# Scan stage: order of the GLA decay work on the GpSimd and Scalar queues within each chunk step

A Trainium2 kernel in raw Bass, reviewed for correctness before it was run.

## The reference

~~~python
import jax, jax.numpy as jnp
from jax import lax
import numpy as np
D_MODEL = 1024
BATCH = 1
SEQ = 128
DEPTH = 1
DEC_BATCH = 1
DEC_SEQ = 2048
PAST_LEN = 128
GRID_W = 64
N_DIR = 2
D_MIX = D_MODEL
NORM_EPS = 1e-6
D_LRU = D_MIX // 4
LRU_BLOCKS = 4
LRU_BW = D_LRU // LRU_BLOCKS
CONV_W = 4
LRU_C = 8.0
D_RW = 3 * D_MIX // 8
RW_HD = 64
RW_HEADS = D_RW // RW_HD
RW_R_W = 64
RW_R_A = 64
RW_R_G = 128
RW_GN_EPS = 64e-5
D_GLA = D_MIX - D_LRU - D_RW
GLA_HEADS = 4
GLA_DV = D_GLA // GLA_HEADS
GLA_DK = GLA_DV // 2
D_GLA_K = GLA_HEADS * GLA_DK
GLA_R = 16
GLA_TAU = 16.0
GLA_CHUNK = 64
RW_COLS = 3 * D_RW + 2 * RW_R_W + 2 * RW_R_A + RW_R_G
GLA_COLS = 2 * D_GLA_K + 2 * D_GLA + N_DIR * GLA_R
N_IN = 2 * D_LRU + RW_COLS + GLA_COLS
N_EXPERTS = 16
D_EXPERT = 1024
EC_FACTOR = 2
kernel_name = 'hybrid_lru_rwkv7_gla_ec_moe_diffusion_step'
def _split(x, sizes):
    return jnp.split(x, np.cumsum(sizes)[:-1].tolist(), axis=-1)
def _rmsnorm(x, g):
    xf = x.astype(jnp.float32)
    y = xf * lax.rsqrt(jnp.mean(xf * xf, axis=-1, keepdims=True) + NORM_EPS)
    return (y * g.astype(jnp.float32)).astype(x.dtype)
def _bidir_shared(z):
    return jnp.stack([z, jnp.flip(z, 1)], 0)
def _bidir_split(z):
    return jnp.stack([z[:, :, 0], jnp.flip(z[:, :, 1], 1)], 0)
def _merge_dirs(o):
    return o[0] + jnp.flip(o[1], 1)
def _to_colmajor(z):
    B, L, C = z.shape
    rows = L // GRID_W
    return z.reshape(B, rows, GRID_W, C).transpose(0, 2, 1, 3).reshape(B, L, C)
def _from_colmajor(z):
    B, L, C = z.shape
    rows = L // GRID_W
    return z.reshape(B, GRID_W, rows, C).transpose(0, 2, 1, 3).reshape(B, L, C)
def _lin_combine(e1, e2):
    a1, b1 = e1
    a2, b2 = e2
    return a1 * a2, a2 * b1 + b2
def _rglru(xl, yl, p, h0):
    B, L, C = xl.shape
    f32 = jnp.float32
    pad = (CONV_W // 2, CONV_W - 1 - CONV_W // 2)
    xc = lax.conv_general_dilated(xl, p['lru_conv_w'][:, None, :], window_strides=(1,), padding=[pad],
                                  dimension_numbers=('NWC', 'WIO', 'NWC'), feature_group_count=C) + p['lru_conv_b']
    xs = _bidir_shared(xc)
    xb = xs.reshape(N_DIR, B, L, LRU_BLOCKS, LRU_BW)
    r = jax.nn.sigmoid(jnp.einsum('dblni,dnij->dblnj', xb, p['lru_wa']).reshape(N_DIR, B, L, C) + p['lru_ba'][:, None, None, :])
    i = jax.nn.sigmoid(jnp.einsum('dblni,dnij->dblnj', xb, p['lru_wx']).reshape(N_DIR, B, L, C) + p['lru_bx'][:, None, None, :])
    log_a = -LRU_C * r.astype(f32) * jax.nn.softplus(-p['lru_lambda'].astype(f32))[:, None, None, :]
    a = jnp.exp(log_a)
    u = jnp.sqrt(-jnp.expm1(2.0 * log_a)) * (i * xs).astype(f32)
    a_cum, u_cum = lax.associative_scan(_lin_combine, (a, u), axis=2)
    h = a_cum * jnp.moveaxis(h0.astype(f32), 1, 0)[:, :, None, :] + u_cum
    out = _merge_dirs(h) * jax.nn.gelu(yl.astype(f32))
    return out.astype(xl.dtype), jnp.moveaxis(h[:, :, -1], 0, 1)
def _rwkv7(cols, p, S0):
    B, L, _ = cols.shape
    f32 = jnp.float32
    prev = jnp.pad(cols, ((0, 0), (1, 0), (0, 0)))[:, :-1]
    nxt = jnp.pad(cols, ((0, 0), (0, 1), (0, 0)))[:, 1:]
    xs = cols + p['rw_mu'][0] * (prev - cols) + p['rw_mu'][1] * (nxt - cols)
    r, k, v, wd, ad, gd = _split(xs, (D_RW, D_RW, D_RW, N_DIR * RW_R_W, N_DIR * RW_R_A, RW_R_G))
    wd = wd.reshape(B, L, N_DIR, RW_R_W)
    ad = ad.reshape(B, L, N_DIR, RW_R_A)
    w_log = -jax.nn.softplus(-(p['rw_w0'] + jnp.einsum('bldr,drc->bldc', jnp.tanh(wd), p['rw_w2'])).astype(f32)) - 0.5
    decay = jnp.exp(-jnp.exp(w_log))
    a = jax.nn.sigmoid((p['rw_a0'] + jnp.einsum('bldr,drc->bldc', ad, p['rw_a2'])).astype(f32))
    g = jax.nn.sigmoid(gd) @ p['rw_g2']
    heads = lambda z: z.reshape(z.shape[:-1] + (RW_HEADS, RW_HD))
    r, k, v = r.astype(f32), k.astype(f32), v.astype(f32)
    kk = heads(k * p['rw_kk'])
    kk = kk * lax.rsqrt(jnp.sum(kk * kk, axis=-1, keepdims=True) + 1e-12)
    kd = k[:, :, None, :] * (1.0 + (a - 1.0) * p['rw_ka'])
    rh, vh, kdh = heads(r), heads(v), heads(kd)
    seq = (_bidir_shared(rh), _bidir_split(heads(decay)), _bidir_shared(kk),
           _bidir_split(heads(a)), _bidir_shared(vh), _bidir_split(kdh))
    seq = tuple(jnp.moveaxis(z, 2, 0) for z in seq)
    def step(S, inp):
        r_t, w_t, kk_t, a_t, v_t, k_t = inp
        sa = jnp.einsum('dbhij,dbhj->dbhi', S, -kk_t)
        S = S * w_t[..., None, :] + sa[..., None] * (kk_t * a_t)[..., None, :] + v_t[..., None] * k_t[..., None, :]
        return S, jnp.einsum('dbhij,dbhj->dbhi', S, r_t)
    S_fin, o = lax.scan(step, jnp.moveaxis(S0.astype(f32), 1, 0), seq)
    o = _merge_dirs(jnp.moveaxis(o, 0, 2))
    mu = jnp.mean(o, axis=-1, keepdims=True)
    var = jnp.mean(jnp.square(o - mu), axis=-1, keepdims=True)
    on = (o - mu) * lax.rsqrt(var + RW_GN_EPS) * heads(p['rw_ln_w']) + heads(p['rw_ln_b'])
    bonus = jnp.einsum('blhn,bldhn,dhn->blh', rh, kdh, p['rw_rk'])[..., None] * vh
    out = (on + bonus).reshape(B, L, D_RW) * g
    return out.astype(cols.dtype), jnp.moveaxis(S_fin, 0, 1)
def _gla(cols, p, S0):
    B, L, _ = cols.shape
    f32 = jnp.float32
    q, k, v, g, gd = _split(cols, (D_GLA_K, D_GLA_K, D_GLA, D_GLA, N_DIR * GLA_R))
    q = q.astype(f32).reshape(B, L, GLA_HEADS, GLA_DK) * (GLA_DK ** -0.5)
    k = k.astype(f32).reshape(B, L, GLA_HEADS, GLA_DK)
    v = v.astype(f32).reshape(B, L, GLA_HEADS, GLA_DV)
    la = jax.nn.log_sigmoid((jnp.einsum('bldr,drc->bldc', gd.reshape(B, L, N_DIR, GLA_R), p['gla_wg2'])
                             + p['gla_bg']).astype(f32)) / GLA_TAU
    la = la.reshape(B, L, N_DIR, GLA_HEADS, GLA_DK)
    n_chunks = L // GLA_CHUNK
    chunked = lambda z: jnp.moveaxis(z.reshape((N_DIR, B, n_chunks, GLA_CHUNK) + z.shape[3:]), 2, 0)
    seq = (chunked(_bidir_shared(q)), chunked(_bidir_shared(k)), chunked(_bidir_shared(v)), chunked(_bidir_split(la)))
    mask = jnp.tril(jnp.ones((GLA_CHUNK, GLA_CHUNK), dtype=bool))[:, :, None, None]
    def step(S, inp):
        qc, kc, vc, lac = inp
        b = jnp.cumsum(lac, axis=2)
        diff = b[:, :, :, None] - b[:, :, None, :]
        dec = jnp.exp(jnp.where(mask, diff, -jnp.inf))
        att = jnp.einsum('dbthk,dbshk,dbtshk->dbhts', qc, kc, dec)
        o = jnp.einsum('dbhts,dbshv->dbthv', att, vc) + jnp.einsum('dbthk,dbhkv->dbthv', qc * jnp.exp(b), S)
        bl = b[:, :, -1]
        S = S * jnp.exp(bl)[..., None] + jnp.einsum('dbshk,dbshv->dbhkv', kc * jnp.exp(bl[:, :, None] - b), vc)
        return S, o
    S_fin, o = lax.scan(step, jnp.moveaxis(S0.astype(f32), 1, 0), seq)
    o = jnp.moveaxis(o, 0, 2).reshape(N_DIR, B, L, GLA_HEADS, GLA_DV)
    o = _merge_dirs(o)
    o = o * lax.rsqrt(jnp.mean(o * o, axis=-1, keepdims=True) + NORM_EPS) * p['gla_norm_w']
    out = o.reshape(B, L, D_GLA) * jax.nn.silu(g.astype(f32))
    return out.astype(cols.dtype), jnp.moveaxis(S_fin, 0, 1)
def _mixers(h, p, states, grid):
    s_lru, s_rw, s_gla = states
    proj = h @ p['w_in']
    xl, yl, rw_cols, gla_cols = _split(proj, (D_LRU, D_LRU, RW_COLS, GLA_COLS))
    o_lru, n_lru = _rglru(xl, yl, p, s_lru)
    o_rw, n_rw = _rwkv7(rw_cols, p, s_rw)
    if grid:
        gla_cols = _to_colmajor(gla_cols)
    o_gla, n_gla = _gla(gla_cols, p, s_gla)
    if grid:
        o_gla = _from_colmajor(o_gla)
    out = jnp.concatenate([o_lru, o_rw, o_gla], axis=-1) @ p['w_out']
    return out, (n_lru, n_rw, n_gla)
def _expert_choice_ffn(h, p):
    B, N, D = h.shape
    cap = EC_FACTOR * N // N_EXPERTS
    probs = jax.nn.softmax((h @ p['w_router']).astype(jnp.float32), axis=-1)
    gates, idx = lax.top_k(jnp.swapaxes(probs, 1, 2), cap)
    xsel = jax.vmap(lambda hb, ib: hb[ib])(h, idx)
    hid = jax.nn.silu(jnp.einsum('becd,edf->becf', xsel, p['w_gate'])) * jnp.einsum('becd,edf->becf', xsel, p['w_up'])
    yo = jnp.einsum('becf,efd->becd', hid, p['w_down']) * gates[..., None].astype(h.dtype)
    return jax.vmap(lambda ib, yb: jnp.zeros((N, D), yb.dtype).at[ib.reshape(-1)].add(yb.reshape(-1, D)))(idx, yo)
def _layer(x, cvec, p, states, grid):
    mods = (jax.nn.silu(cvec) @ p['w_ada'] + p['b_ada'])[..., None, :]
    sh1, sc1, g1, sh2, sc2, g2 = jnp.split(mods, 6, axis=-1)
    h = _rmsnorm(x, p['norm1_g']) * (1 + sc1) + sh1
    o, new_states = _mixers(h, p, states, grid)
    x = x + g1 * o
    h = _rmsnorm(x, p['norm2_g']) * (1 + sc2) + sh2
    x = x + g2 * _expert_choice_ffn(h, p)
    return x, new_states
def setup_inputs(seed: int = 0) -> dict:
    key = jax.random.key(seed)
    ks = iter(jax.random.split(key, 48))
    f32 = jnp.float32
    nrm = lambda shape, scale: jax.random.normal(next(ks), shape, f32) * scale
    unif = lambda shape, lo, hi: jax.random.uniform(next(ks), shape, f32, lo, hi)
    u = unif((DEPTH, N_DIR, D_LRU), 0.9, 0.999)
    sig = u ** (1.0 / LRU_C)
    return {
        'x_prompt': nrm((BATCH, SEQ, D_MODEL), 1.0),
        'x_sample': nrm((DEC_BATCH, DEC_SEQ, D_MODEL), 1.0),
        'c': nrm((DEC_BATCH, D_MODEL), 1.0),
        'state_lru': nrm((DEC_BATCH, DEPTH, N_DIR, D_LRU), 0.5),
        'state_rwkv': nrm((DEC_BATCH, DEPTH, N_DIR, RW_HEADS, RW_HD, RW_HD), 0.1),
        'state_gla': nrm((DEC_BATCH, DEPTH, N_DIR, GLA_HEADS, GLA_DK, GLA_DV), 0.1),
        'c_ctx': nrm((D_MODEL,), 1.0),
        'norm1_g': 1.0 + nrm((DEPTH, D_MODEL), 0.05),
        'norm2_g': 1.0 + nrm((DEPTH, D_MODEL), 0.05),
        'w_ada': nrm((DEPTH, D_MODEL, 6 * D_MODEL), 0.5 * D_MODEL ** -0.5),
        'b_ada': nrm((DEPTH, 6 * D_MODEL), 0.05),
        'w_in': nrm((DEPTH, D_MODEL, N_IN), D_MODEL ** -0.5),
        'lru_conv_w': nrm((DEPTH, CONV_W, D_LRU), CONV_W ** -0.5),
        'lru_conv_b': nrm((DEPTH, D_LRU), 0.01),
        'lru_wa': nrm((DEPTH, N_DIR, LRU_BLOCKS, LRU_BW, LRU_BW), LRU_BW ** -0.5),
        'lru_ba': nrm((DEPTH, N_DIR, D_LRU), 0.01),
        'lru_wx': nrm((DEPTH, N_DIR, LRU_BLOCKS, LRU_BW, LRU_BW), LRU_BW ** -0.5),
        'lru_bx': nrm((DEPTH, N_DIR, D_LRU), 0.01),
        'lru_lambda': jnp.log(sig) - jnp.log1p(-sig),
        'rw_mu': unif((DEPTH, 2, RW_COLS), 0.0, 0.5),
        'rw_w0': unif((DEPTH, N_DIR, D_RW), -6.0, 1.0),
        'rw_w2': nrm((DEPTH, N_DIR, RW_R_W, D_RW), RW_R_W ** -0.5),
        'rw_a0': nrm((DEPTH, N_DIR, D_RW), 0.1),
        'rw_a2': nrm((DEPTH, N_DIR, RW_R_A, D_RW), RW_R_A ** -0.5),
        'rw_g2': nrm((DEPTH, RW_R_G, D_RW), RW_R_G ** -0.5),
        'rw_kk': 0.85 + nrm((DEPTH, D_RW), 0.05),
        'rw_ka': 1.0 + nrm((DEPTH, D_RW), 0.05),
        'rw_rk': nrm((DEPTH, N_DIR, RW_HEADS, RW_HD), 0.1),
        'rw_ln_w': 1.0 + nrm((DEPTH, D_RW), 0.05),
        'rw_ln_b': nrm((DEPTH, D_RW), 0.01),
        'gla_wg2': nrm((DEPTH, N_DIR, GLA_R, D_GLA_K), GLA_R ** -0.5),
        'gla_bg': nrm((DEPTH, N_DIR, D_GLA_K), 0.5),
        'gla_norm_w': 1.0 + nrm((DEPTH, GLA_HEADS, GLA_DV), 0.05),
        'w_out': nrm((DEPTH, D_MIX, D_MODEL), D_MIX ** -0.5),
        'w_router': nrm((DEPTH, D_MODEL, N_EXPERTS), D_MODEL ** -0.5),
        'w_gate': nrm((DEPTH, N_EXPERTS, D_MODEL, D_EXPERT), D_MODEL ** -0.5),
        'w_up': nrm((DEPTH, N_EXPERTS, D_MODEL, D_EXPERT), D_MODEL ** -0.5),
        'w_down': nrm((DEPTH, N_EXPERTS, D_EXPERT, D_MODEL), D_EXPERT ** -0.5),
        'final_norm_g': 1.0 + nrm((D_MODEL,), 0.05),
    }
def reference(x_prompt, x_sample, c, state_lru, state_rwkv, state_gla, c_ctx, norm1_g, norm2_g, w_ada, b_ada,
              w_in, lru_conv_w, lru_conv_b, lru_wa, lru_ba, lru_wx, lru_bx, lru_lambda, rw_mu, rw_w0, rw_w2,
              rw_a0, rw_a2, rw_g2, rw_kk, rw_ka, rw_rk, rw_ln_w, rw_ln_b, gla_wg2, gla_bg, gla_norm_w, w_out,
              w_router, w_gate, w_up, w_down, final_norm_g):
    def layer_params(l):
        return {'norm1_g': norm1_g[l], 'norm2_g': norm2_g[l], 'w_ada': w_ada[l], 'b_ada': b_ada[l],
                'w_in': w_in[l], 'lru_conv_w': lru_conv_w[l], 'lru_conv_b': lru_conv_b[l],
                'lru_wa': lru_wa[l], 'lru_ba': lru_ba[l], 'lru_wx': lru_wx[l], 'lru_bx': lru_bx[l],
                'lru_lambda': lru_lambda[l], 'rw_mu': rw_mu[l], 'rw_w0': rw_w0[l], 'rw_w2': rw_w2[l],
                'rw_a0': rw_a0[l], 'rw_a2': rw_a2[l], 'rw_g2': rw_g2[l], 'rw_kk': rw_kk[l], 'rw_ka': rw_ka[l],
                'rw_rk': rw_rk[l], 'rw_ln_w': rw_ln_w[l], 'rw_ln_b': rw_ln_b[l], 'gla_wg2': gla_wg2[l],
                'gla_bg': gla_bg[l], 'gla_norm_w': gla_norm_w[l], 'w_out': w_out[l], 'w_router': w_router[l],
                'w_gate': w_gate[l], 'w_up': w_up[l], 'w_down': w_down[l]}
    params = [layer_params(l) for l in range(DEPTH)]
    f32 = jnp.float32
    bp = x_prompt.shape[0]
    zero = (jnp.zeros((bp, N_DIR, D_LRU), f32),
            jnp.zeros((bp, N_DIR, RW_HEADS, RW_HD, RW_HD), f32),
            jnp.zeros((bp, N_DIR, GLA_HEADS, GLA_DK, GLA_DV), f32))
    xp = x_prompt
    ctx_states = []
    for l in range(DEPTH):
        xp, st = _layer(xp, c_ctx, params[l], zero, False)
        ctx_states.append(st)
    y_prompt = _rmsnorm(xp, final_norm_g)
    new_state_lru = jnp.stack([s[0] for s in ctx_states], axis=1).astype(x_prompt.dtype)
    new_state_rwkv = jnp.stack([s[1] for s in ctx_states], axis=1).astype(x_prompt.dtype)
    new_state_gla = jnp.stack([s[2] for s in ctx_states], axis=1).astype(x_prompt.dtype)
    xs = x_sample
    for l in range(DEPTH):
        xs, _ = _layer(xs, c, params[l], (state_lru[:, l], state_rwkv[:, l], state_gla[:, l]), True)
    y_sample = _rmsnorm(xs, final_norm_g)
    return (y_prompt, y_sample, new_state_lru, new_state_rwkv, new_state_gla)
_drawn_inputs = setup_inputs
def setup_inputs(seed=0):
    import zlib
    import numpy as np
    out = dict(_drawn_inputs(seed))
    spreads = {}
    factors = {'state_lru': 5.888,
     'state_rwkv': 8.0,
     'state_gla': 8.0,
     'norm2_g': 5.187,
     'lru_ba': 36.369,
     'lru_bx': 8.0,
     'rw_ln_w': 6.862,
     'rw_ln_b': 24.618,
     'gla_norm_w': 8.0}
    for name, (base, spread) in spreads.items():
        noise = np.random.default_rng([zlib.crc32(name.encode()), seed]).standard_normal(out[name].shape)
        drawn = base * np.exp(spread * noise) if base else spread * noise
        out[name] = __import__('jax').numpy.asarray(drawn.astype(out[name].dtype))
    for name, factor in factors.items():
        out[name] = (out[name] * factor).astype(out[name].dtype)
    return out
~~~

## The kernel before

This version passed the check below.

Parts that the change does not touch are left out, as marked.

~~~python
from contextlib import ExitStack
import numpy as np
import concourse.bass as bass
from concourse import mybir
F32 = mybir.dt.float32
F32R = mybir.dt.float32r
U32 = mybir.dt.uint32
ALU = mybir.AluOpType
ACT = mybir.ActivationFunctionType
AX = mybir.AxisListType
P = 128
D = 1024
KD = D // P
T_CTX, T_LAT = 128, 2048
T = T_CTX + T_LAT
GRID_W = 64
GRID_H = T_LAT // GRID_W
SEGS = ((0, T_CTX), (T_CTX, T_LAT))
BANK = 512
MOD_FIRST, MOD_LAST = 2 * D, 5 * D
D_LRU = 256
RW_HEADS, RW_HD = 6, 64
D_RW = RW_HEADS * RW_HD
GLA_HEADS, GLA_DK, GLA_DV = 4, 48, 96
D_GLA = GLA_HEADS * GLA_DV
D_GLA_K = GLA_HEADS * GLA_DK
GLA_R = 16
RW0 = 2 * D_LRU
RW_LORA = RW0 + 3 * D_RW
GLA0 = RW_LORA + 3 * P
N_IN = GLA0 + 2 * D_GLA_K + 2 * D_GLA + 2 * GLA_R
C = 64
NCH = T // C
NCH_CTX = T_CTX // C
LEVELS = 6
REC = 4 * C
N_EXP, D_EXP = 16, 1024
CAP_LAT, CAP_CTX = 2 * T_LAT // N_EXP, 2 * T_CTX // N_EXP
EPS = 1e-6
TOK_BLOCKS = [(b, min(BANK, T - b)) for b in range(0, T, BANK)]
class Stage:
# ... lines 42 to 50 left out
    def sb(self, name, shape, dt=F32):
        return self.stack.enter_context(self.nc.sbuf_tensor(f"{self.name}_{name}", shape, dt))
    def ps(self, name, shape=(P, BANK)):
        return self.stack.enter_context(self.nc.psum_tensor(f"{self.name}_{name}", list(shape), F32))
    def sem(self, name):
        self.sems[name] = self.nc.alloc_semaphore(name=f"{self.name}_{name}")
# ... lines 57 to 61 left out
def stage_modulation(nc, c, c_ctx, w_ada, b_ada, mods):
    NB = MOD_FIRST // BANK
# ... lines 64 to 145 left out
def project_norm(nc, x_prompt, x_sample, norm1_g, mods, ident_d, w_in, hT, vt):
    TILES = T // P
# ... lines 148 to 291 left out
GREC = 4 * C
MIX_BLOCKS = [(b, min(448, T - b)) for b in range(0, T, 448)]
MIX_COLS = ([(RW_LORA + j * P, P) for j in range(3)] + [(c, P) for c in (0, D_LRU, P, D_LRU + P)]
# ... lines 295 to 297 left out
MIX_V = GLA0 + 2 * D_GLA_K
def column_major(ap):
    return ap[:, T_CTX:T].rearrange("p (r c) -> p c r", c=GRID_W)
def project_and_prepare(nc, a, hT, mods, proj, lact, mixT, rec, v_rows, decay, gate, bonus, vt, grec):
    NB = len(MIX_BLOCKS)
    UNITS = len(MIX_COLS) * NB
    W = MIX_BLOCKS[0][1]
    OUTS, ACCS = 2, 4
    assert sorted(MIX_COLS)[0][0] == 0 and sum(w for _, w in MIX_COLS) == N_IN - D_GLA
    CT_LORA, CT_LRU, CT_RW, CT_GD, CT_QK = 0, 3, 7, 16, 17
    MB = (MOD_LAST - MOD_FIRST) // BANK
    KH = KD // 2
    MOD_HALF_AT = [1 + 3 * x // 2 for x in range(2 * MB)]
    MOD_AT = [MOD_HALF_AT[2 * q + 1] + 1 for q in range(MB)]
    NT = D_LRU // P
    LORA_AT, LORA_SLOTS = 20, 8
    LRU_N = 4 * NT
    LRU_SLOT = [27, 30, 33, 36, 40, 44, 47, 50]
    HP = D_RW // P
    RW_N, RW_AT, RW_STEP = HP * NB, 55, 3
    GP = GLA_HEADS // 2
    GLA_BLOCKS = [(0, T_CTX)] + [(t, BANK) for t in range(T_CTX, T, BANK)]
    GNB = len(GLA_BLOCKS)
    GLA_N, GLA_AT, GLA_STEP = GP * GNB, RW_AT + RW_N * RW_STEP + 1, 1
    SLOTS = GLA_AT + GLA_N * GLA_STEP + 6
    LR, LRAW = 6, 4
    LORA_ORDER = (2, 0, 1)
    RATE = float(2.718281828459045 ** -0.5)
    SERIES = 9
# ... lines 327 to 330 left out
    with Stage(nc, "mix") as st:
# ... lines 332 to 358 left out
        LRU_BLOCKS = ((0, 1024), (1024, 1152))
        LW = LRU_BLOCKS[1][1]
# ... lines 361 to 423 left out
        N_LPAR = NT * (1 + 1 + 4 + 2 + 2)
        N_SOFT = 4 + SERIES + 3
# ... lines 426 to 1420 left out
def gla_constants():
    parts = [np.concatenate([m, m], 0) for d in range(2) for m in [j.T for j in joins(d)] + [np.eye(C)]]
    p = np.arange(P)[:, None]
    places = [np.tile(np.arange(CAP_LAT), (P, 1)), T_CTX + CAP_LAT * (p % (T_LAT // CAP_LAT)), T_LAT * p]
    return np.concatenate(parts + places, 1).astype(np.float32)
def stage_scans(nc, parts, rec, decay, v_rows, consts_d, state_in, new_state, o, grec, vt, gla_consts_d, gla_state_in, gla_new_state, gla_o):
    G, UN, GN = 2, 3, 2
    NL = LEVELS - 1
    NB = 3
    W = rwkv_constants().shape[1]
    NS = LEVELS + 2
    NA = LEVELS + 1
    WG = gla_constants().shape[1]
    CA = 4
    HALVES = (slice(0, 64), slice(64, 128))
    LOW, HIGH = HALVES
    with Stage(nc, "scn") as st:
# ... lines 1438 to 1444 left out
        SV = [st.sb(f"SV{u}", [P, G, UN, 2, C]) for u in range(NB)]
        Vc = [st.sb(f"Vc{u}", [P, G, UN, C]) for u in range(NB)]
        LM = [[st.sb(f"LM{g}{u}", [P, UN, LEVELS, C]) for g in range(G)] for u in range(2)]
# ... lines 1448 to 1450 left out
        RK, BK = ([st.sb(f"{x}{g}", [P, UN, 2, C]) for g in range(G)] for x in ("RK", "BK"))
        Os = [[st.sb(f"O{g}{u}", [P, UN, C]) for u in range(2)] for g in range(G)]
        SX = st.sb("SX", [P, G * UN, C])
        total = st.sb("total", [P, G, UN, NCH])
        gcon = st.sb("gcon", [P, WG])
        gmask = [gcon[:, g * NA * C:(g + 1) * NA * C].rearrange("p (l t) -> p l t", l=NA) for g in range(G)]
# ... lines 1457 to 1459 left out
        F = [[st.sb(f"F{g}{u}", [P, NS, GN, C]) for g in range(G)] for u in range(2)]
        QF, KF = ([st.sb(f"{x}{g}", [P, LEVELS, GN, C]) for g in range(G)] for x in ("QF", "KF"))
        qe, kh = ([st.sb(f"{x}{g}", [P, GN, C]) for g in range(G)] for x in ("qe", "kh"))
        AM = [st.sb(f"AM{g}", [P, NA, GN, C]) for g in range(G)]
# ... lines 1464 to 1467 left out
        HW = UN * C
# ... lines 1469 to 1484 left out
        l_mm, kr_mm, rk_mm, bk_mm, x_mm, kT_mm = (st.sem(n) for n in ("l_mm", "kr_mm", "rk_mm", "bk_mm", "x_mm", "kT_mm"))
        y_mm, ys_done, yu_mm, t_step, u_step = (each(n) for n in ("y_mm", "ys_done", "yu_mm", "t_step", "u_step"))
        x_done, sa_mm, sa_done, o_mm, o_done, s_mm, s_faded, s_done = (each(n) for n in (
            "x_done", "sa_mm", "sa_done", "o_mm", "o_done", "s_mm", "s_faded", "s_done"))
        o_out = [st.sem2(f"o_out{g}") for g in range(G)]
        state0 = st.sem("state0")
        sx_mm, sx_out, sx_stored, sx_in, imported = (st.sem(n) for n in (
            "sx_mm", "sx_out", "sx_stored", "sx_in", "imported"))
        diffs, slot6, absd, expd, qf_done, qk_done, kf_done, kT_done = (each(n) for n in (
            "diffs", "slot6", "absd", "expd", "qf_done", "qk_done", "kf_done", "kT_done"))
        att_a, att_b, masked, folded, att_sum, go_mm, go_done, gs_done = (each(n) for n in (
            "att_a", "att_b", "masked", "folded", "att_sum", "go_mm", "go_done", "gs_done"))
        go_out = [st.sem2(f"go_out{g}") for g in range(G)]
        gstate_out, gstate_in = st.sem("gstate_out"), st.sem("gstate_in")
        N_REC, N_GREC = 16 * 5 * G, 16 * (GN + 2) * G
        def v3(ap):
            return ap.rearrange("p (j t) -> p j t", j=UN)
        def reached(c):
            return (c, NCH_CTX - 1 - c if c < NCH_CTX else NCH + NCH_CTX - 1 - c)
        def each_step(chunk):
            for c in range(NCH + 1):
                chunk(c, c < NCH, c > 0)
        def segment(c):
            return int(c >= NCH_CTX)
        def gla_states(t, g):
            return t[0, 0, g].rearrange("(j h) k v -> h k j v", h=2)
        with st.block() as block:
            @block.sync
            def _(sp):
                sp.dma_start(con[:, :], consts_d).then_inc(con_in, 16)
                sp.dma_start(gcon[:, :], gla_consts_d[:, 0:WG]).then_inc(con_in, 16)
                sp.dma_start(total[:, :, :, :], decay).then_inc(con_in, 16)
                def load(c):
                    u, at = c % NB, reached(c)
                    for g in range(G):
                        js, rows = slice(UN * g, UN * (g + 1)), slice(at[g] * C, at[g] * C + C)
                        chunk_rec = rec[g, :, at[g]:at[g] + 1, :, :]
                        sp.dma_start(plain[u][:, js, :].rearrange("p j w -> p (j w)"), chunk_rec.rearrange("p c j w -> p (c j w)")).then_inc(rec_in[u], 16)
                        for j in range(GN):
                            sp.dma_start(grc[u][:, g, j, :].rearrange("p (f t) -> p f t", t=C), grec[j, :, :, rows]).then_inc(grec_in[u], 16)
                        for h in range(2):
                            sp.dma_start(SV[u][HALVES[1 - h], g, :, h, :], v_rows[rows, :].rearrange("t (j h v) -> h t j v", h=2, j=UN)[h]).then_inc(rec_in[u], 16)
                            sp.dma_start(Vc[u][HALVES[h], g, :, :], v_rows[rows, :].rearrange("t (j h v) -> h t j v", h=2, j=UN)[h]).then_inc(rec_in[u], 16)
                            sp.dma_start(gv[u][HALVES[h], g, :, :], vt[rows, :].rearrange("t (j h x) -> h t j x", h=2, j=GN)[h]).then_inc(grec_in[u], 16)
                def store(c):
                    u, at = c % 2, reached(c)
                    for g in range(G):
                        rows = gla_o[g, at[g] * C:at[g] * C + C, :]
                        sp.wait_ge(con_in, 48)
                        sp.wait_ge(go_done[g], c + 1)
                        for h in range(2):
                            sp.dma_start(rows.rearrange("t (j h x) -> h t j x", h=2, j=GN)[h], gOs[g][u][HALVES[h], :, :]).then_inc(go_out[g][u], 16)
                    for g in range(G):
                        rows = o[g, at[g] * C:at[g] * C + C, :]
                        sp.wait_ge(con_in, 48)
                        sp.wait_ge(o_done[g], c + 1)
                        for h in range(2):
                            sp.dma_start(rows.rearrange("t (j h v) -> h t j v", h=2, j=UN)[h], Os[g][u][HALVES[h], :, :]).then_inc(o_out[g][u], 16)
                def freed(c):
                    for g in range(G):
                        sp.wait_ge(s_done[g], c + 1)
                        sp.wait_ge(o_done[g], c + 1)
                        sp.wait_ge(gs_done[g], c + 1)
                def load_states():
                    sp.wait_ge(state0, 3 * G)
                    for g in range(G):
                        for h in range(2):
                            sp.dma_start(SX[HALVES[h], UN * g:UN * (g + 1), :],
                                         state_in[0, 0, g].rearrange("(j h) v k -> h v j k", h=2)[h]).then_inc(sx_in, 16)
                            sp.dma_start(gSs[1][g][64 * h:64 * h + GLA_DK, :, :], gla_states(gla_state_in, g)[h]).then_inc(gstate_in, 16)
                def store_states():
                    sp.wait_ge(sx_out, 1)
                    for g in range(G):
                        sp.wait_ge(gs_done[g], NCH_CTX)
                        for h in range(2):
                            sp.dma_start(new_state[0, 0, g].rearrange("(j h) v k -> h v j k", h=2)[h], SX[HALVES[h], UN * g:UN * (g + 1), :]).then_inc(sx_stored, 16)
                            sp.dma_start(gla_states(gla_new_state, g)[h], gSs[0][g][64 * h:64 * h + GLA_DK, :, :]).then_inc(gstate_out, 16)
                for c in range(NB):
                    load(c)
                load_states()
                for c in range(NCH):
                    if c == NCH_CTX + 1:
                        store_states()
                    if c < NCH - NB:
                        freed(c)
                        load(c + NB)
                    parts.load_ahead(sp, c)
                    store(c)
                for g in range(G):
                    for u in range(2):
                        sp.wait_ge(o_out[g][u], 32 * NCH // 2)
                        sp.wait_ge(go_out[g][u], 32 * NCH // 2)
                sp.wait_ge(sx_stored, 64)
                sp.wait_ge(gstate_out, 64)
            @block.gpsimd
            def _(pool):
                pool.wait_ge(con_in, 48)
                def differences(g, c):
                    u = c % NB
                    pool.wait_ge(grec_in[u], N_GREC * (c // NB + 1))
                    pool.wait_ge(absd[g], c)
                    b = grc[u][:, g, :, (2 + g) * C:(3 + g) * C]
                    for l in range(LEVELS):
                        h = 1 << l
                        m_at = h - 1 if g == 0 else h
                        bl = b.rearrange("p j (s w) -> p j s w", w=2 * h)
                        out = Dd[g][:, l, :, :].rearrange("p j (s w) -> p j s w", w=2 * h)
                        pool.tensor_tensor(out, bl, bl[:, :, :, m_at:m_at + 1].to_broadcast([P, GN, C // (2 * h), 2 * h]), ALU.subtract)
                    end = C - 1 if g == 0 else 0
                    pool.tensor_tensor(Dd[g][:, LEVELS + 1, :, :], b, b[:, :, end:end + 1].to_broadcast([P, GN, C]), ALU.subtract).then_inc(diffs[g], 1)
                def levels_decayed(g, c):
                    u, f = c % NB, F[c % 2][g]
                    q, k = grc[u][:, g, :, 0:C], grc[u][:, g, :, C:2 * C]
                    pool.wait_ge(expd[g], c + 1)
                    pool.wait_ge(att_b[g], c)
                    pool.tensor_tensor(KF[g][:, :, :, :], k.unsqueeze(1).to_broadcast([P, LEVELS, GN, C]), f[:, 0:LEVELS, :, :], ALU.mult).then_inc(kf_done[g], 1)
                    pool.tensor_tensor(QF[g][:, :, :, :], q.unsqueeze(1).to_broadcast([P, LEVELS, GN, C]), f[:, 0:LEVELS, :, :], ALU.mult).then_inc(qf_done[g], 1)
                def ends_decayed(g, c):
                    u, f = c % NB, F[c % 2][g]
                    q, k = grc[u][:, g, :, 0:C], grc[u][:, g, :, C:2 * C]
                    pool.wait_ge(go_mm[g], c)
                    pool.tensor_tensor(kh[g][:, :, :], k, f[:, LEVELS + 1, :, :], ALU.mult)
                    pool.tensor_tensor(qe[g][:, :, :], q, f[:, LEVELS, :, :], ALU.mult).then_inc(qk_done[g], 1)
                def faded(g, c):
                    at = reached(c)[g]
                    pool.wait_ge(s_done[g], c)
                    if c == 0:
                        pool.wait_ge(state0, 3 * G)
                    if c == NCH_CTX:
                        pool.wait_ge(imported, 1)
                    pool.tensor_tensor(Sd[g][:, :, :], Ss[segment(c)][g][:, :, :], total[:, g, :, at:at + 1].to_broadcast([P, UN, C]), ALU.mult).then_inc(s_faded[g], 1)
                def chunk(c, own, tail):
                    if not own:
                        return
                    levels_decayed(0, c)
                    levels_decayed(1, c)
                    for g in range(G):
                        ends_decayed(g, c)
                        faded(g, c)
                    if c + 1 < NCH:
                        differences(0, c + 1)
                        differences(1, c + 1)
                for g in range(G):
                    differences(g, 0)
                each_step(chunk)
            @block.scalar
            def _(act):
                act.wait_ge(con_in, 48)
                def magnitudes(g, c):
                    u = c % NB
                    act.wait_ge(grec_in[u], N_GREC * (c // NB + 1))
                    act.wait_ge(absd[g], c)
                    act.activation(Dd[g][:, LEVELS, :, :], grc[u][:, g, :, (2 + g) * C:(3 + g) * C], ACT.Copy).then_inc(slot6[g], 1)
                    act.wait_ge(slot6[g], c + 1)
                    act.wait_ge(diffs[g], c + 1)
                    if c >= 2:
                        act.wait_ge(qf_done[g], c - 1)
                        act.wait_ge(qk_done[g], c - 1)
                        act.wait_ge(gs_done[g], c - 1)
                    f = F[c % 2][g]
                    act.activation(f[:, :, :, :], Dd[g][:, :, :, :], ACT.Abs).then_inc(absd[g], 1)
                def decays(g, c):
                    f = F[c % 2][g]
                    act.wait_ge(absd[g], c + 1)
                    act.activation(f[:, :, :, :], f[:, :, :, :], ACT.Exp, scale=-1.0 / 16.0).then_inc(expd[g], 1)
                def keys_turned(g, c):
                    act.wait_ge(kT_mm, c + 1)
                    act.copy(kT[g][:, :, :], pKT[g].rearrange("p (j k) -> p j k", j=GN)).then_inc(kT_done[g], 1)
                def grown(c, l):
                    for g in range(G):
                        if l < NL:
                            act.wait_ge(t_step[g], (NL - 1) * c + l)
                        else:
                            act.wait_ge(yu_mm[g], NL * c + l)
                        act.copy(Ui[c % 2][g][:, :, :], v3(pYU[g])).then_inc(u_step[g], 1)
                def found(c):
                    act.wait_ge(x_mm, c + 1)
                    for g in range(G):
                        act.copy(Xs[g][:, :, :], v3(pX[g])).then_inc(x_done[g], 1)
                def keys_by_token(c):
                    act.wait_ge(bk_mm, c + 1)
                    act.wait_ge(s_mm[1], c)
                    for g in range(G):
                        for h in range(2):
                            last = act.copy(BK[g][:, :, h, :], v3(pBK[g][h]))
                        last.then_inc(bk_done[g], 1)
                def corrected(c):
                    for g in range(G):
                        act.wait_ge(sa_mm[g], c + 1)
                        for h, p in enumerate(HALVES):
                            last = act.copy(SV[c % NB][p, g, :, h, :], v3(pSA[g])[p])
                        last.then_inc(sa_done[g], 1)
                def chunk_out(g, c):
                    u = c % 2
                    act.wait_ge(o_mm[g], c + 1)
                    if c >= 2:
                        act.wait_ge(o_out[g][u], 32 * (c // 2))
                    act.copy(Os[g][u][:, :, :], v3(pO[g])).then_inc(o_done[g], 1)
                def gla_out(g, c):
                    u = c % 2
                    act.wait_ge(go_mm[g], c + 1)
                    act.wait_ge(s_done[g], c + 1)
                    if c >= 2:
                        act.wait_ge(go_out[g][u], 32 * (c // 2))
                    act.copy(gOs[g][u][:, :, :], g2[g][:, 0:GN * GLA_DV].rearrange("p (j x) -> p j x", j=GN)).then_inc(go_done[g], 1)
                def chunk(c, own, tail):
                    more = c + 1 < NCH
                    if tail:
                        corrected(c - 1)
                    if own:
                        if c:
                            decays(1, c)
                        grown(c, 1)
                    if tail:
                        chunk_out(0, c - 1)
                        chunk_out(1, c - 1)
                    if own:
                        grown(c, 2)
                    if tail:
                        gla_out(0, c - 1)
                        gla_out(1, c - 1)
                    if own:
                        grown(c, 3)
                        found(c)
                        keys_by_token(c)
                        keys_turned(0, c)
                        keys_turned(1, c)
                        if more:
                            magnitudes(0, c + 1)
                        grown(c, 4)
                        if more:
                            decays(0, c + 1)
                        grown(c, 5)
                        if more:
                            magnitudes(1, c + 1)
                for g in range(G):
                    magnitudes(g, 0)
                    decays(g, 0)
                each_step(chunk)
            @block.tensor
            def _(pe):
                pe.wait_ge(con_in, 48)
                pe.wait_ge(state0, 3 * G)
                def heads(out, lhsT, rhs, start=True, stop=True):
                    for p in HALVES:
                        mm = pe.matmul(out[p], lhsT[p], rhs[p], start=start, stop=stop)
                    return mm
                def cols(ps, j, w):
                    return ps[:, j * w:(j + 1) * w]
                def units(g):
                    return [(x, UN * g + x) for x in range(UN)]
                def strict(c):
                    u = c % NB
                    pe.wait_ge(rec_in[u], N_REC * (c // NB + 1))
                    if c > 1:
                        pe.wait_ge(s_done[1], c - 1)
                        pe.wait_ge(go_done[1], c - 1)
                    for g in range(G):
                        for x, j in units(g):
                            mm = heads(cols(pL[g], x, C), plain[u][:, j, 2 * C:3 * C], plain[u][:, j, 0:C])
                    mm.then_inc(l_mm, 1)
                def values_seen(c):
                    u = c % NB
                    pe.wait_ge(gs_done[1], c)
                    pe.wait_ge(o_done[1], c)
                    if c == NCH_CTX - 1:
                        pe.wait_ge(imported, 1)
                    if c == NCH_CTX:
                        pe.wait_ge(sx_out, 1)
                    for g in range(G):
                        for x, j in units(g):
                            mm = heads(cols(pX[g], x, C), plain[u][:, j, 3 * C:4 * C], plain[u][:, j, 0:C])
                    mm.then_inc(kr_mm, 1)
                def read_out(g, c):
                    u = c % NB
                    pe.wait_ge(gs_done[0], c)
                    pe.wait_ge(o_done[0], c)
                    pe.wait_ge(s_done[0], c)
                    pe.wait_ge(go_done[0], c)
                    for x, j in units(g):
                        for h, p in enumerate(HALVES):
                            for half, keys in ((HALVES[h], slice(2 * C, 3 * C)), (HALVES[1 - h], slice(3 * C, 4 * C))):
                                mm = pe.matmul(cols(pRK[g][h], x, C)[half], plain[u][p, j, keys], plain[u][p, j, C:2 * C], start=True, stop=True)
                    if g:
                        mm.then_inc(rk_mm, 1)
                def keys_by_token(c):
                    u = c % NB
                    for g in range(G):
                        pe.wait_ge(rk_done[g], c + 1)
                    for g in range(G):
                        for x, j in units(g):
                            for h, p in enumerate(HALVES):
                                for half, keys in ((HALVES[h], slice(2 * C, 3 * C)), (HALVES[1 - h], slice(3 * C, 4 * C))):
                                    mm = pe.matmul(cols(pBK[g][h], x, C)[half], plain[u][p, j, keys], eye[p], start=True, stop=True)
                    mm.then_inc(bk_mm, 1)
                def joined(c, l):
                    for g in range(G):
                        if l == 1:
                            pe.wait_ge(t0_done[g], c + 1)
                        else:
                            pe.wait_ge(t_step[g], (NL - 1) * c + l - 1)
                        for x in range(UN):
                            mm = heads(cols(pY[g], x, C), LM[c % 2][g][:, x, l, :], Ti[c % 2][g][:, x, :])
                        mm.then_inc(y_mm[g], 1)
                def grown(c, l):
                    for g in range(G):
                        pe.wait_ge(ys_done[g], NL * c + l)
                        pe.wait_ge(u_step[g], NL * c + l - 1)
                        for x in range(UN):
                            mm = heads(cols(pYU[g], x, C), Ys[g][:, x, :], Ui[c % 2][g][:, x, :])
                        mm.then_inc(yu_mm[g], 1)
                def state_seen(c):
                    u, S = c % NB, Ss[segment(c)]
                    for g in range(G):
                        pe.wait_ge(kr_done[g], c + 1)
                    if c == NCH_CTX:
                        pe.wait_ge(imported, 1)
                    for g in range(G):
                        pe.wait_ge(s_done[g], c)
                        for x, j in units(g):
                            heads(cols(pX[g], x, C), plain[u][:, j, 0:C], S[g][:, x, :], stop=False)
                            mm = heads(cols(pX[g], x, C), KR[g][:, x, :], Vc[u][:, g, x, :], start=False)
                    mm.then_inc(x_mm, 1)
                def corrected(g, c):
                    pe.wait_ge(x_done[g], c + 1)
                    pe.wait_ge(u_step[g], NL * (c + 1))
                    pe.wait_ge(masked[g], c + 1)
                    for x in range(UN):
                        mm = heads(cols(pSA[g], x, C), Ui[c % 2][g][:, x, :], Xs[g][:, x, :])
                    mm.then_inc(sa_mm[g], 1)
                def state_grown(g, c):
                    u = c % NB
                    pe.wait_ge(bk_done[g], c + 1)
                    pe.wait_ge(sa_done[g], c + 1)
                    for x in range(UN):
                        for h, p in enumerate(HALVES):
                            mm = pe.matmul(cols(pS[g], x, C)[p], BK[g][:, x, h, :], SV[u][:, g, x, h, :], start=True, stop=True)
                    mm.then_inc(s_mm[g], 1)
                def chunk_out(g, c):
                    u, S = c % NB, Ss[segment(c)]
                    pe.wait_ge(rk_done[g], c + 1)
                    pe.wait_ge(sa_done[g], c + 1)
                    pe.wait_ge(masked[g], c + 1)
                    for x, j in units(g):
                        out = cols(pO[g], x, C)
                        heads(out, plain[u][:, j, C:2 * C], S[g][:, x, :], stop=False)
                        for h, p in enumerate(HALVES):
                            mm = pe.matmul(out[p], RK[g][:, x, h, :], SV[u][:, g, x, h, :], start=False, stop=True)
                    mm.then_inc(o_mm[g], 1)
                def keys_turned(c):
                    for g in range(G):
                        pe.wait_ge(qk_done[g], c + 1)
                        pe.wait_ge(x_done[g], c + 1)
                    for g in range(G):
                        for j in range(GN):
                            mm = heads(cols(pKT[g], j, C), kh[g][:, j, :], eye)
                    mm.then_inc(kT_mm, 1)
                def attention(g, c):
                    u = c % NB
                    for e in (bk_done if g == 0 else kT_done):
                        pe.wait_ge(e, c + 1)
                    if g:
                        pe.wait_ge(lm_done[1], min(c + 2, NCH))
                    pe.wait_ge(kf_done[g], c + 1)
                    pe.wait_ge(qf_done[g], c + 1)
# ... lines 1850 to 1888 left out
                def chunk(c, own, tail):
# ... lines 1890 to 1908 left out
                    if own:
# ... lines 1910 to 1915 left out
                        values_seen(c)
                        if c + 1 < NCH:
                            strict(c + 1)
                        grown(c, 3)
# ... lines 1920 to 1931 left out
            def _(dve):
# ... lines 1933 to 2009 left out
                def chunk(c, own, tail):
                    more = c + 1 < NCH
                    if own:
                        joined(c, 1)
# ... lines 2014 to 2025 left out
                    if own:
# ... lines 2027 to 2034 left out
                        turned(c, 3)
                        if more:
                            strict(0, c + 1)
                        joined(c, 4)
                        if more:
                            strict(1, c + 1)
                            pairs(0, c + 1)
                        turned(c, 4)
                        attention_masked(0, c)
                        joined(c, 5)
                        if more:
                            pairs(1, c + 1)
                        attention_masked(1, c)
# ... lines 2048 to 2052 left out
class MixParts:
    PW = 2 * P
    UN = D_RW // P
# ... lines 2056 to 2088 left out
def stage_mix_out(nc, parts, rw_o, bonus, gate, gla_o, proj, x_prompt, x_sample, mixT, y, h2, probs_lat, probs_ctx):
    PW = 2 * P
    PARTS = D // PW
    UN = D_RW // P
    LRU_K = D_LRU // P
    GN_EPS = 64e-5
    GATE0 = GLA0 + 2 * D_GLA_K + D_GLA
    TILES = T // P
    LAST = 7
    assert D_GLA == D_RW and LRU_K + 2 * UN == KD
    with Stage(nc, "out") as st:
# ... lines 2100 to 2127 left out
        N_PAR = 16 * (1 + 3 * UN)
# ... lines 2129 to 2438 left out
class Parts:
    BLOCKS = [(0, P), (P, P), (CAP_LAT, CAP_CTX)]
    PW = 2 * P
    GU = 2 * (D_EXP // PW)
    COUNT = GU + D // PW
    RAW, RING, EARLY = 3, 4, 3
# ... lines 2445 to 2461 left out
def stage_route(nc, parts, probs_lat, probs_ctx, con_d, ident_d, sorted_d, picked, c, c_ctx, w_ada, b_ada, mods):
    RUNS, RUN = P // N_EXP, T_LAT // (P // N_EXP)
# ... lines 2464 to 2639 left out
def stage_experts(nc, parts, h2, y, mods, picked):
    blocks = parts.BLOCKS
    N_SLOT = CAP_LAT + CAP_CTX
    KE = D_EXP // P
    GU, PARTS, RAW, RING = parts.GU, parts.COUNT, parts.RAW, parts.RING
# ... lines 2645 to 2648 left out
    with Stage(nc, "moe") as st:
# ... lines 2650 to 2666 left out
        with st.block() as block:
            @block.sync
            def _(sp):
                for v in range(2):
                    sp.dma_start(res_row[:, v, :], mods[v:v + 1, 5 * D:6 * D].to_broadcast([P, D])).then_inc(par_in, 16)
                def body(e, more):
                    for k in range(PARTS):
                        if k < parts.EARLY and isinstance(e, int) and e == 0:
# ... lines 2675 to 2705 left out
            def _(pe):
# ... lines 2707 to 2725 left out
                def back(e, i):
# ... lines 2727 to 2730 left out
                    mm.then_inc(back_mm[i % 2], 1)
                def body(e, more):
                    for u in range(2):
                        pe.wait_ge(x_lo[u], KD // 2 * (e + 1))
                    for q in range(GU // 2):
                        for s, (ps, done) in enumerate(((ps_g, gate_mm), (ps_u, up_mm))):
                            k = 2 * q + s
                            part_ready(e, k)
                            for tile in range(2):
# ... lines 2740 to 2749 left out
                                if k == 0 and tile == 0 and not (isinstance(e, int) and e == 0):
                                    back(e - 1, KD - 1)
                    if more:
                        pe.wait_ge(silu_done, KE * (e + 1))
                        turn(e + 1, 0)
                    for i in range(KD):
# ... lines 2756 to 2760 left out
                        mm.then_inc(used[k % RING] if tile else down_mm[0], 1)
                        if more and i + 1 < KD:
                            turn(e + 1, i + 1)
                        if i:
# ... lines 2765 to 2770 left out
            def _(act):
# ... lines 2772 to 2775 left out
                def x_high(e, k):
                    act.wait_ge(turned, KD * e + k + 1)
                    act.copy(xT[0][:, k, :], ps_g[k % 2][:, 0:N_SLOT]).then_inc(x_hi[k % 2], 1)
                def body(e, more):
                    for q in range(GU // 2):
                        for f in (2 * q, 2 * q + 1):
# ... lines 2782 to 2795 left out
                    for i in range(KD):
                        if more:
                            x_high(e + 1, i)
                        if i % 2:
# ... lines 2800 to 2803 left out
                        act.copy(yoT[:, i % 2, :], ps_o[i % 2][:, 0:N_SLOT]).then_inc(yt_done[i % 2], 1)
                        if more and i % 2:
                            split(e + 1, i // 2)
                for k in range(parts.EARLY, RING):
# ... lines 2808 to 2812 left out
            def _(dve):
# ... lines 2814 to 2819 left out
                def scale(e, i):
# ... lines 2821 to 2829 left out
                    last.then_inc(scaled[i % 2], 1)
                def body(e, more):
                    for q in range(GU // 2):
                        if q == 0 and not (isinstance(e, int) and e == 0):
# ... lines 2834 to 2847 left out
                    for i in range(KD):
                        if more:
                            x_low(e + 1, i)
                        if i:
                            scale(e, i - 1)
                        if more and i % 2:
                            split(e + 1, i // 2)
                for k in range(RING):
# ... lines 2856 to 2860 left out
def stage_final(nc, y, final_g, y_prompt, y_sample):
    TILES, RING = T // P, 4
# ... lines 2863 to 2915 left out
def build_program(nc, a):
    def scratch(name, shape, dt=F32):
        return nc.dram_tensor(name, list(shape), dt, kind="Internal").ap()
    mods, proj, mixT = scratch("mods", (2, 6 * D)), scratch("proj", (N_IN, T)), scratch("mixT", (D, T))
    rec, gate, bonus = scratch("rec", (2, P, NCH, D_RW // P, REC)), scratch("gate", (D_RW, T)), scratch("bonus", (D_RW, T))
    decay = scratch("decay", (P, 2, D_RW // P, NCH))
    o_rw, o_gla = scratch("o_rw", (2, T, D_RW)), scratch("o_gla", (2, T, D_GLA))
    v_rows, lact = scratch("v_rows", (T, D_RW)), scratch("lact", (2, P, T))
# ... lines 2924 to 2940 left out
_OUTS = [("y_prompt", (1, T_CTX, D)), ("y_sample", (1, T_LAT, D)), ("new_lru", (1, 1, 2, D_LRU)),
         ("new_rwkv", (1, 1, 2, RW_HEADS, RW_HD, RW_HD)), ("new_gla", (1, 1, 2, GLA_HEADS, GLA_DK, GLA_DV))]
def kernel(**inputs):
# ... lines 2944 to 2949 left out
    for name, value in {**inputs, **constants}.items():
        value = np.ascontiguousarray(value)
        arrays[f"in_{name}"] = value
        aps[name] = nc.dram_tensor(f"in_{name}", value.shape, mybir.dt.from_np(value.dtype), kind="ExternalInput").ap()
    for name, shape in _OUTS:
        aps[name] = nc.dram_tensor(f"out_{name}", list(shape), F32, kind="ExternalOutput").ap()
# ... lines 2956 to 2959 left out
~~~

## The change

The change starts the next chunk's gated-linear-attention decay chain for group 0 earlier. GpSimd issues `differences(0, c + 1)` right after `levels_decayed(0, c)`, and ScalarE takes `magnitudes(0, c + 1)` before `grown(c, 3)`. Group 1's level products move behind the end-of-chunk products and state fades, so the short products that gate `keys_turned` and the RWKV state update are issued sooner.

~~~diff
--- before.py
+++ after.py
@@ -1616,14 +1616,15 @@
                 def chunk(c, own, tail):
                     if not own:
                         return
                     levels_decayed(0, c)
-                    levels_decayed(1, c)
+                    if c + 1 < NCH:
+                        differences(0, c + 1)
                     for g in range(G):
                         ends_decayed(g, c)
                         faded(g, c)
+                    levels_decayed(1, c)
                     if c + 1 < NCH:
-                        differences(0, c + 1)
                         differences(1, c + 1)
                 for g in range(G):
                     differences(g, 0)
                 each_step(chunk)
@@ -1703,15 +1704,15 @@
                     if tail:
                         gla_out(0, c - 1)
                         gla_out(1, c - 1)
                     if own:
+                        if more:
+                            magnitudes(0, c + 1)
                         grown(c, 3)
                         found(c)
                         keys_by_token(c)
                         keys_turned(0, c)
                         keys_turned(1, c)
-                        if more:
-                            magnitudes(0, c + 1)
                         grown(c, 4)
                         if more:
                             decays(0, c + 1)
                         grown(c, 5)
~~~

## The check

The check is the build for the chip, then a run in the instruction-level simulator with its race detector on. The run must end, and the outputs must be finite and agree with the reference within bounds. The ways it can end:

A. it passes
B. a data race: two accesses to the same memory (SBUF, PSUM or DRAM) that nothing orders, a PSUM bank conflict among them
C. a semaphore race: a wait that different increments can meet, or an increment or clear that is not ordered with a wait and can change what the wait sees
D. deadlock or hang: instructions wait on each other for ever, whether the build finds the cycle, the simulator stops, or the run times out
E. NaN or inf turns up in an output or on the way
F. wrong values: finite, but they differ from the reference by more than the check allows
G. a read of memory that was never written or still holds another tile's data, or an access out of bounds
H. the build refuses the kernel: no space, an operand or instruction that the hardware rules do not allow, or a check of the builder such as low-precision accumulation
I. the chip stops the program with an error

## The review, before the run

**GpSimd order.** Before: levels 0, levels 1, ends 0, faded 0, ends 1, faded 1, differences 0, differences 1. After: levels 0, differences 0, ends 0, faded 0, ends 1, faded 1, levels 1, differences 1.

**F, the decay factors (least trusted).** ScalarE writes `F[c % 2][g]` twice, with Abs in `magnitudes` and with Exp in place in `decays`. The Exp signals `expd[g]`. GpSimd reads slots 0..5 in `levels_decayed` and slots `LEVELS` and `LEVELS + 1` in `ends_decayed`.

The only GpSimd wait on `expd` is `pool.wait_ge(expd[g], c + 1)`, inside `levels_decayed`. `ends_decayed` waits only for `go_mm[g] >= c`. It therefore relied on `levels_decayed(g, c)` having run earlier on the same queue. That still holds for g = 0. For g = 1, `ends_decayed(1, c)` now precedes `levels_decayed(1, c)`.

Trip c = 0, the waits GpSimd has passed on reaching `ends_decayed(1, 0)`:
- `con_in`, and the `grec_in` counts for chunks 0 and 1
- `expd[0] >= 1` and `absd[0] >= 1`
- `state0 >= 6`, which no visible ScalarE instruction increments
- `att_b[0]`, `go_mm` and `s_done` at 0, all trivial

ScalarE runs `magnitudes(0,0)`, `decays(0,0)`, `magnitudes(1,0)`, `decays(1,0)`. So `expd[0] >= 1` covers nothing of group 1. The Abs and Exp writes to `F[0][1]` are unordered with the reads `f[:, LEVELS + 1, :, :]` and `f[:, LEVELS, :, :]`. The Trainium skill's architecture overview says engines run in parallel and synchronise only through semaphores, so no other edge exists.

For c >= 1, `go_mm[1] >= c` and `s_done[0] >= c` concern chunk c-1. ScalarE issues `decays(1, c)` after `corrected(c - 1)`, and no visible wait ties it to those signals.

In time, GpSimd first does two 768-element products, seven differences, ends 0 and a fade after `expd[0]`. ScalarE needs only a copy, an Abs and an Exp of 1024 elements. The values are probably right when read, so wrong numbers or NaN are less likely to show than the detector's report of the missing order.

**Reuse of F.** `magnitudes(g, c)` waits for `qf_done`, `qk_done` and `gs_done` at c-1. Both GpSimd readers are named separately, so the swapped order is safe for the later overwrite.

**Dd.** `differences(0, c + 1)` waits for `absd[0] >= c + 1`, the Abs that read the previous contents. Safe.

**KF, QF, kh, qe.** `att_b[g] >= c` guards the first pair and `go_mm[g] >= c` the second. Both waits stayed inside the moved functions. Safe.

**grc reload.** `freed(c)` waits for `gs_done[g] >= c + 1`. Group 1's level products now follow its `qk_done`, but PE's `attention(1, c)` waits for `kf_done` and `qf_done`, and the state matmul should follow it in PE order. Looks safe.

**Deadlock.** The earlier `magnitudes(0, c + 1)` needs `diffs[0] >= c + 2`. That needs `levels_decayed(0, c)`, hence `att_b[0] >= c` from chunk c-1's attention, and `absd[0] >= c + 1` from ScalarE's previous trip. It also needs `gs_done[0] >= c`. PE's `values_seen(c)` waits for `gs_done[1] >= c` before `grown(c, 3)`, so the tail is expected to finish without ScalarE's third growth step. `imported` is already required by PE in chunk `NCH_CTX - 1`. No cycle found, though some PE and VectorE lines are not shown.

**Semaphore counts.** Each signal still rises once per chunk and group; only positions moved. For c = NCH-1 both differences are skipped, as is `magnitudes`. No count changes.

**Shapes and numerics.** Operands and arithmetic are unchanged.

Chances: A 4%, B 86%, C 2%, D 3%, E 1%, F 1%, G 2%, H 1%, I 0%.

Forecast: B

## The result

The version failed with a data race.

~~~text
RaceCondition: Single-core race (core 0)
READ(scn_F10) without proper synchronization with prior op WRITE(scn_F10) which is Activation instruction #662, but this READ is only synchronized with Activation instructions through #659.
Prior Instruction I-12139 : ACT Activation wait:S[scn_absd_1]>=1 out=[dt.float32@scn_F10_set:[[1024, 128], [1, 1024]]] in=[dt.float32@scn_F10_set:[[1024, 128], [1, 1024]], 0, -0.0625, 0] func=ActivationFunctionType.Exp  update:S[scn_expd_1]++1
Current Instruction I-10931 :  PL TensorTensor wait:S[scn_go_mm_1]>=0 out=[dt.float32@scn_kh1_set:[[128, 128], [1, 128]]] in=[dt.float32@scn_grc0_set+576:[[1024, 128], [256, 2], [1, 64]], dt.float32@scn_F10_set+896:[[1024, 128], [1, 128]]] op=AluOpType.mult 
~~~

## The repair

A later version passed the same check. Against the failing version:

~~~diff
--- before.py
+++ after.py
@@ -1613,22 +1613,23 @@
                     if c == NCH_CTX:
                         pool.wait_ge(imported, 1)
                     pool.tensor_tensor(Sd[g][:, :, :], Ss[segment(c)][g][:, :, :], total[:, g, :, at:at + 1].to_broadcast([P, UN, C]), ALU.mult).then_inc(s_faded[g], 1)
                 def chunk(c, own, tail):
                     if not own:
                         return
                     levels_decayed(0, c)
                     if c + 1 < NCH:
                         differences(0, c + 1)
-                    for g in range(G):
-                        ends_decayed(g, c)
-                        faded(g, c)
+                    ends_decayed(0, c)
+                    faded(0, c)
+                    faded(1, c)
                     levels_decayed(1, c)
+                    ends_decayed(1, c)
                     if c + 1 < NCH:
                         differences(1, c + 1)
                 for g in range(G):
                     differences(g, 0)
                 each_step(chunk)
             @block.scalar
             def _(act):
                 act.wait_ge(con_in, 48)
                 def magnitudes(g, c):
~~~

## Why

**The fault.** The change moved `levels_decayed(1, c)` behind the loop `for g in range(G): ends_decayed(g, c); faded(g, c)`. Only `levels_decayed` contains `pool.wait_ge(expd[g], c + 1)`. `ends_decayed` reads `f[:, LEVELS + 1, :, :]` and `f[:, LEVELS, :, :]` but waits only on `go_mm[g]`. Its claim to a finished `F` came from the earlier `levels_decayed(g, c)` on the same queue. Group 0 kept that order; group 1 lost it.

**The message, decoded.**
- The tensor name is `f"F{g}{u}"`, so `scn_F10` is g = 1, u = 0, which is `F[0][1]`.
- Its row holds NS × GN × C = 8 × 2 × 64 = 1024 elements. Offset 896 is 7 × 128, which is slot `LEVELS + 1`.
- The other input, `scn_grc0_set+576`, is 512 for group 1 plus 64 for `k`.
- The output is `scn_kh1_set`, so the read is the first product of `ends_decayed(1, c)`. Its wait, `S[scn_go_mm_1]>=0`, makes c = 0.
- The write is the in-place Exp of `decays(1, 0)`: it waits `S[scn_absd_1]>=1` and increments `scn_expd_1`.

**The numbers 662 and 659.** Before its step loop ScalarE issues six activations: copy, Abs, Exp for group 0, then copy, Abs, Exp for group 1. If the tool numbers activations consecutively, #662 is group 1's Exp, #661 its Abs, #660 its copy and #659 group 0's Exp. GpSimd had waited for exactly that last one, through `expd[0] >= 1` in `levels_decayed(0, 0)`. Nothing it had passed reached further.

**Later trips.** For c >= 1 no printed wait orders the Exp before the read either, though the PE lines that signal `go_mm[1]` are left out. `faded(0, c)` waits `s_done[0] >= c`, and PE's state matmul, which presumably precedes that signal, waits for `sa_done[0]` from `corrected(c - 1)`. ScalarE issues `decays(1, c)` after that function. The tool stopped at trip 0, so later trips are not run.

**The repair.** The line that removes the fault is `ends_decayed(1, c)` placed after `levels_decayed(1, c)`. The `expd[1] >= c + 1` wait then comes first on the GpSimd queue, and the Exp that meets it follows the Abs on ScalarE's queue. Both writes are ordered before both reads. This is a real order that the kernel now waits for, not a silenced check.

Unrolling the loop is only the means. `faded(1, c)` stays ahead of `levels_decayed(1, c)`, which is harmless because it reads `Ss` and `total`, writes `Sd`, and never touches `F`. The early `differences(0, c + 1)` and the early `magnitudes(0, c + 1)` are unchanged in the version that passes, so neither was at fault.

An alternative is to put `pool.wait_ge(expd[g], c + 1)` into `ends_decayed` itself, which would order its reads of `F` behind the Exp wherever `levels_decayed(g, c)` stands (not run).

**Not settled.** No run shows whether the read ever met unfinished data. The exact edges of later trips depend partly on lines left out.

## On a chip

It could do harm: if GpSimd reached the product before ScalarE's Exp had written, `kh` and `qe` of group 1 could be built from earlier contents, raw magnitudes or half-updated factors, giving wrong values without an error. This rests on the code and on the Trainium skill's architecture overview, which calls unsynchronised access to the same memory by two engines a real hazard. No chip run is shown, so whether the timing would lose the race is open.

## The review in hindsight

The review was right on the letter, the buffer and the trip. The deciding step was to ask which wait on `expd` covers each GpSimd reader of `F`. It found the only one inside `levels_decayed`, and saw that `ends_decayed(1, c)` now runs first. Its list of waits passed at c = 0 agrees with the tool's "through #659", on the numbering assumed above.

One argument is weak. "The values are probably right when read" rests on a timing sketch of trip 0, where ScalarE runs both groups' activations back to back before the loop.

For c >= 1 the margin is different. ScalarE issues `decays(1, c)` only after `corrected(c - 1)`, while GpSimd is released into `ends_decayed(1, c)` by `s_done[0] >= c` and `go_mm[1] >= c`, signals of the same chunk c-1. Unless a left-out line holds `go_mm[1]` back behind it, the Exp of 1024 elements may then be still running or not yet issued. The review quoted that placement but did not carry it into its estimate. The forecast did not depend on it.

## What to carry to other kernels

When calls are reordered on one engine's queue, list for each moved or overtaken function the buffers it reads or writes and find the wait that covers each one. If that wait sits in a neighbouring function, queue order was part of the synchronisation, and a swap that puts the function ahead of that wait removes it. Do this per group index: here group 0 kept its order while group 1 lost it, and group 0's `expd` signal for a chunk comes before group 1's writes for that chunk on ScalarE's queue, so it could not cover them.
